# A change to a kernel

A Trainium2 kernel in raw Bass. Each change is traced through the code before it is run; then its result is given, and at the end why.

## The inputs

From the reference program:

~~~python
D_MODEL = 2048
BATCH = 1
SEQ = 512
DEPTH = 2
D_MIX = D_MODEL
BR = D_MIX // 4
CONV_A_WIDTH = 3
ATT_HEADS = 8
ATT_HEAD_DIM = BR // ATT_HEADS
DILATIONS = ((128, 1), (512, 4), (2048, 16))
BLK = 128
REL_BUCKETS = 32
REL_MAX_DIST = 2048
LRU_HEADS = 8
LRU_HEAD_DIM = BR // LRU_HEADS
CONV_C_WIDTH = 4
LRU_C = 8.0
S5_CH = 16
S5_GROUPS = BR // S5_CH
S5_STATE = 64
N_IN = 4 * BR + 4 * BR + 2 * BR + 2 * BR
ALPHA = (2 * DEPTH) ** 0.25
BETA = (8 * DEPTH) ** -0.25
LN_EPS = 1e-5
kernel_name = "hybrid_parallel_conv_dilattn_rglru_s5"
~~~

The reference program's inputs, by name, type and shape:

~~~text
x: float32 [1, 512, 2048]
c: float32 [1, 2048]
rel_bias: float32 [32, 8]
w_ada: float32 [2, 2048, 6144]
b_ada: float32 [2, 6144]
w_in: float32 [2, 2048, 6144]
conv_a: float32 [2, 3, 512]
conv_c: float32 [2, 4, 512]
conv_c_b: float32 [2, 512]
lru_wa: float32 [2, 8, 64, 64]
lru_ba: float32 [2, 512]
lru_wx: float32 [2, 8, 64, 64]
lru_bx: float32 [2, 512]
lru_lambda: float32 [2, 512]
s5_lam_re: float32 [2, 32, 64]
s5_lam_im: float32 [2, 32, 64]
s5_log_dt: float32 [2, 32]
s5_b_re: float32 [2, 32, 64, 16]
s5_b_im: float32 [2, 32, 64, 16]
s5_c_re: float32 [2, 32, 16, 64]
s5_c_im: float32 [2, 32, 16, 64]
s5_d: float32 [2, 512]
s5_w_glu: float32 [2, 512, 512]
s5_b_glu: float32 [2, 512]
w_out: float32 [2, 2048, 2048]
ln_g: float32 [2, 2048]
ln_b: float32 [2, 2048]
~~~

## The kernel

This version passes the check below. Parts that the changes do not touch are left out, as marked.

~~~python
import math
from contextlib import ExitStack
import numpy as np
import concourse.bass as bass
from concourse import mybir
F32 = mybir.dt.float32
F32R = mybir.dt.float32r
I32 = mybir.dt.int32
ALU = mybir.AluOpType
ACT = mybir.ActivationFunctionType
AX_X = mybir.AxisListType.X
P = 128
D = 2048
S = 512
DEPTH = 2
BR = D // 4
KT = D // P
CT = BR // P
ST = S // P
# ... lines 20 to 26 left out
ALPHA = (2 * DEPTH) ** 0.25
# ... lines 28 to 31 left out
LRU_C = 8.0
GELU_C = math.sqrt(2 / math.pi)
UNITS = ("d_u", "c_x", "q", "k", "v", "c_g", "d_g", "a_c", "a_x", "b_g", "a_g", "a_b")
COLUMN = dict(a_b=0, a_c=1, a_x=2, a_g=3, q=4, k=5, v=6, b_g=7, c_x=8, c_g=9, d_u=10, d_g=11)
HALF = 2 * len(UNITS)
KH = KT // 2
NRAW, NHL = 3, 2
# ... lines 39 to 44 stand in the diff
ADA_CHUNKS = (((0, 32), (1, 0)), ((1, 32),))
ADA_PLACES = 16
OWN_STEPS = (170, 169)
ROWS = {}
_n = 0
for _name, _rows in (("conv_a", 12), ("conv_c", 16), ("conv_c_b", 4), ("lru_ba", 4), ("lru_bx", 4),
                     ("lru_lambda", 4), ("s5_d", 4), ("s5_b_glu", 4), ("ln_g", 16), ("ln_b", 16),
# ... lines 52 to 60 left out
    def __init__(self, sem, per=0, first=0):
        self.sem, self.per, self.first, self.local = sem, per, first, 0
    def at(self, n, step=0):
        return step * self.per + (self.first + n)
# ... lines 65 to 78 left out
def trunk(nc, A, out):
    x_norm = nc.dram_tensor("x_norm_scratch", (S, D), F32, kind="Internal").ap()
    bias_row_d = nc.dram_tensor("bias_row_scratch", (HEADS, 640), F32, kind="Internal").ap()
    bias_d = nc.dram_tensor("bias_tile_scratch", (HEADS, P, S), F32, kind="Internal").ap()
    with ExitStack() as ctx:
# ... lines 84 to 87 left out
        op_hi = sb("op_hi", [P, KT, S], F32R)
        op_lo = sb("op_lo", [P, KT, S], F32R)
        y_t = sb("y_t", [P, KT, S])
# ... lines 91 to 96 left out
        work = sb("work", [P, 20, S])
# ... lines 98 to 111 left out
        ident = sb("ident", [P, P])
        ones = sb("ones", [P, P])
# ... lines 114 to 119 left out
        ada_t = sb("ada_t", [P, DEPTH, 48])
# ... lines 121 to 123 left out
        glu_hb = sb("glu_hb", [P, DEPTH, 4])
        hs = sb("hs", [P, 2, KT])
        gate1 = sb("gate1", [P, KT])
# ... lines 127 to 133 left out
        u_d, xc, q_t, k_t, v_t = (work[:, i, :] for i in range(5))
        u_swap = work[:, 17, :]
        s5_s = [work[:, 5 + i, :] for i in range(5)]
        s5_cc = s5_s[3][:, 0:256].rearrange("p (i g s) -> p i g s", i=2, g=2)
        s5_raw = s5_s[4][:, 0:256].rearrange("p (i s) -> p i s", i=4)
        w_glu = work[:, 5:9, :]
        v_s = work[:, 10, :].rearrange("p (k d) -> p k d", k=ST)
        prob = work[:, 11:14, :].rearrange("p a b -> p (a b)")
        lru_s = [work[:, 11 + i, :] for i in range(3)]
        p_t = [(work[:, 14, :], work[:, 15, :]), (q_t, k_t)]
        gx = work[:, 16:18, :]
        gt = work[:, 18:20, :]
        silu_d = late[:, :, :]
        ax = xp[:, 3:3 + S]
        gel = s5_s[3]
        gate_b = work[:, 0:4, :]
        scale_acc = [ada_acc[:, 0, :], ada_acc[:, 1, :], ada_acc[:, 2, :], work[:, 12, :]]
        glu_t = work[:, 14:18, :]
        ln_prev = work[:, 4:12, :].rearrange("p (i a) b -> p i (a b)", i=2)
        ln_last = [v.rearrange("p a b -> p (a b)") for v in (work[:, 14:18, :], ada_in[:, :, :])]
        out_hi = [w_hi[:, 0, :], w_hi[:, 1, :], w_hi_x[:, 0, :], w_hi_x[:, 1, :]]
        out_lo = [w_lo[:, 0, :], w_lo[:, 1, :], w_lo_x[:, 0, :], w_lo_x[:, 1, :]]
        def before(n):
            return BY_TOKENS if n == W_OUT - 1 else n + 1 - NHL
        def slot_of(n):
# ... lines 159 to 165 stand in the diff
        dt_row = late[0:16, 1, 2 * P:4 * P]
        j_int = late[:, 2, 0:TC].bitcast(I32)
        tmp = late[:, 3, 0:2 * P].rearrange("p (a l b) -> p a l b", a=8, l=DEPTH)
        pro_ring = [raw[:, i, :].rearrange("p (i n) -> p i n", i=2) for i in range(NRAW)]
        pro_ring += [ada_in[:, 0:2, :], ada_in[:, 2:4, :], bias_t[:, :, :],
                     rot[:, :, :, :].rearrange("p i q t -> p i (q t)")]
        pro_acc = [ada_acc[:, 0:2, :], work[:, 18:20, :]]
        P_AT = [0, 128, 384, 768]
        prob_of = [[prob[:, at:at + P * (t + 1)] for t, at in enumerate(P_AT)],
# ... lines 175 to 177 left out
        bank = [ctx.enter_context(nc.psum_tensor(f"bank{i}", [P, S], F32)) for i in range(8)]
# ... lines 179 to 191 left out
        x_io = signal("x_io")
# ... lines 193 to 199 left out
        for l in range(DEPTH):
# ... lines 201 to 257 left out
        x_v = A["x"].rearrange("b (s p) n -> p (b s) n", p=P)
        xn_v = x_norm.rearrange("(s p) n -> p s n", p=P)
# ... lines 260 to 265 left out
        def _(sp):
# ... lines 267 to 282 left out
            for a in range(4 * KT):
                chunk, k = a // KT, a % KT
# ... lines 285 to 287 left out
                if a == 10:
                    sp.wait_ge(bias_io.sem, 16)
                    for h in range(HEADS):
                        src = bass.AP(tensor=bias_row_d.tensor, offset=bias_row_d[h, 0:1].offset, ap=[[1, P], [1, S]])
                        sp.dma_start(work[:, h, :], src).then_inc(bias_io.sem, 16)
                if a == 12:
                    sp.dma_start(z, x_v).then_inc(x_io.sem, 16)
                if a >= PRO_RING:
                    sp.wait_ge(pro_used.sem, a - PRO_RING + 1)
                sp.dma_start(pro_ring[(a - 1) % PRO_RING],
                             w_ada_v[0, k, :, 0:4 * BR * 2].rearrange("p (i n) -> p i n", i=2)
                             [:, :, chunk * S:(chunk + 1) * S]).then_inc(pro_in[(a - 1) % PRO_RING].sem, 16)
            sp.wait_ge(bias_done.sem, HEADS)
            sp.dma_start(bias_d.rearrange("h p t -> p h t"), work[:, 8:16, :]).then_inc(bias_io.sem, 16)
            for l, s in enumerate(layers):
                if l == 0:
                    sp.wait_ge(pro_used.sem, 4 * KT - PRO_RING + NRAW)
                else:
                    sp.wait_ge(layers[l - 1].raw_used.sem, layers[l - 1].raw_used.at(W_OUT, CT))
# ... lines 307 to 325 left out
                def bias_loads(step):
                    if step:
                        sp.wait_ge(s.to_act.sem, s.to_act.at(2, step - 1))
                    elif l:
                        sp.wait_ge(layers[l - 1].mm_done.sem, layers[l - 1].mm_done.at(W_OUT, CT))
# ... lines 331 to 336 left out
                for step in range(CT):
                    for n in range(HALF):
# ... lines 339 to 343 left out
                        if step == 0 and n == NRAW - 1:
                            if l == 0:
                                sp.wait_ge(bias_io.sem, 16 * 10)
                                sp.wait_ge(pro_used.sem, 4 * KT)
# ... lines 348 to 350 left out
                        if step < CT - 1:
# ... lines 352 to 355 left out
                        for place in range(ADA_PLACES):
                            if max(3 * place // 2 + 1, 1 + place, 2 - step) == n:
                                for a in range(place * per_place, (place + 1) * per_place):
                                    of, part = ADA_CHUNKS[l][a // KT]
                                    ada_load(a, step, w_ada_v[of, a % KT, :, step * S + part * P:(step + 1) * S + part * P])
                    if step < CT - 1:
                        s5_loads(step + 1)
                def scale_pair(pair):
                    for a in (2 * pair, 2 * pair + 1):
# ... lines 365 to 397 stand in the diff
                        sp.dma_start(xn_v[:, t, :], z[:, t, :]).then_inc(x_io.sem, 16)
                else:
                    for t in range(ST):
                        sp.wait_ge(s.xn.sem, t + 1)
                        sp.dma_start(out_v[:, t, :], z[:, t, :]).then_inc(out_dma.sem, 16)
                    sp.wait_ge(out_dma.sem, 16 * ST)
        @block.gpsimd
        def _(pool):
            for sig in (*layers[0].from_one, *layers[1].from_one):
                pool.sem_inc(sig.sem, 1)
            pool.memset(ident[:, :], 0.0).then_inc(const_done.sem, 1)
# ... lines 409 to 411 left out
            pool.affine_select(out=ident[:, :], in_=ident[:, :], compare_op=ALU.not_equal, fill=1.0, base=0,
# ... lines 413 to 418 left out
            pool.memset(ones[:, :], 1.0).then_inc(const_done.sem, 1)
# ... lines 420 to 449 left out
            for l, s in enumerate(layers):
                pool.sem_inc(s.raw_used.sem, NRAW)
                def split_lo(n, step, ahead=0):
                    pool.wait_ge(s.neg_done.sem, s.neg_done.at(n + 1, step) + ahead * HALF)
                    pool.dma_start(w_lo[:, n % NHL, :], raw[:, n % NRAW, :], accum_op=ALU.add)\
                        .then_inc(s.lo_in[n % NHL].sem, 16)
                for k in range(KT):
# ... lines 457 to 459 left out
                    pool.wait_ge(s.op_hi.sem, k + 1)
                    pool.wait_ge(s.hf_done.sem, k + 1)
                    pool.tensor_tensor(op_lo[:, k, :], hf[:, k % 2, :], op_hi[:, k, :].bitcast(F32),
                                       ALU.subtract).then_inc(s.op_lo.sem, 1)
# ... lines 464 to 469 left out
        def _(act):
            act.wait_ge(setup_dve.sem, 1)
            act.activation(cond[:, :], ada_b[:, 0, 48:64], ACT.Tanh, scale=0.5).then_inc(setup_act.sem, 1)
# ... lines 473 to 476 left out
            act.activation(tmp[:, 0, :, :], tmp[:, 0, :, :], ACT.Tanh, scale=0.5).then_inc(setup_act.sem, 1)
            act.activation(tmp[:, 5, :, :], tmp[:, 1, :, :], ACT.Sin, scale=TWO_PI).then_inc(setup_act.sem, 1)
            act.activation(tmp[:, 6, :, :], tmp[:, 1, :, :], ACT.Sin, scale=TWO_PI / 2).then_inc(setup_act.sem, 1)
# ... lines 480 to 482 left out
            act.activation(tmp[:, 4, :, 0:4], tmp[:, 3, :, 0:4], ACT.Tanh, scale=0.5).then_inc(setup_act.sem, 1)
            for h in range(HEADS):
                act.wait_ge(bias_mm.sem, h + 1)
                act.activation(work[:, 8 + h, :], bank[3 + h % 4][:, :], ACT.Copy).then_inc(bias_done.sem, 1)
            for l, s in enumerate(layers):
                def split_hi(n, step, ahead=0):
                    slot = s.raw_in[n % NRAW]
                    act.wait_ge(slot.sem, slot.at(16 * (n // NRAW + 1), step) + ahead * slot.per)
                    act.wait_ge(s.hi_used.sem, s.hi_used.at(n + 1 - NHL, step) + ahead * HALF)
                    act.activation(w_hi[:, n % NHL, :], raw[:, n % NRAW, :], ACT.Copy).then_inc(s.hi_done.sem, 1)
                    act.wait_ge(s.mm_done.sem, s.mm_done.at(n + 1 - NHL, step) + ahead * HALF)
                    act.activation(w_lo[:, n % NHL, :], raw[:, n % NRAW, :], ACT.Copy, scale=-1.0)\
                        .then_inc(s.neg_done.sem, 1)
                for k in range(KT):
# ... lines 497 to 501 left out
                    if k >= 2:
                        act.wait_ge(s.op_lo.sem, k - 1)
                    scale, shift = hs[:, 0, k:k + 1], hs[:, 1, k:k + 1]
                    act.activation(op_hi[:, k, :], bank[3 + k % 4][:, :], ACT.Identity, scale=scale, bias=shift)\
                        .then_inc(s.op_hi.sem, 1)
                    act.activation(hf[:, k % 2, :], bank[3 + k % 4][:, :], ACT.Identity, scale=scale, bias=shift)\
                        .then_inc(s.hf_done.sem, 1)
                with act.Fori(0, CT) as ct:
                    def unit(name):
                        u = UNITS.index(name)
                        act.wait_ge(s.mm_done.sem, s.mm_done.at(2 * u + 2, ct))
                        return bank[u % 2][:, :], s.free[u % 2]
                    def copy(name, dst, scale=1.0):
                        ps, free = unit(name)
                        act.activation(dst, ps, ACT.Copy, scale=scale).then_inc(free.sem, 1)
                    def gate(name, i, use):
                        ps, free = unit(name)
                        act.wait_ge(s.gate_used[i].sem, s.gate_used[i].at(use, ct))
                        act.activation(gt[:, i, :], ps, ACT.Tanh, scale=0.5)
                        act.activation(gx[:, i, :], ps, ACT.Copy).then_inc(free.sem, 1)
                    def exps(h):
                        act.wait_ge(s.to_act.sem, s.to_act.at(2, ct))
                        for t in range(ST):
                            i = ST * h + t
                            e = act.activation(prob_of[h][t], prob_of[h][t], ACT.Exp, bias=soft[:, 1, i:i + 1],
                                               scale=1.0, accum_out=soft[:, 2, i:i + 1])
                        e.then_inc(s.from_act.sem, 1)
                    def p_copy(g):
# ... lines 530 to 532 left out
                        for h in range(2):
                            act.wait_ge(s.full[5 + h].sem, s.full[5 + h].at(1 + ST + g + 1, ct))
                            act.activation(p_t[h][g % 2][:, 0:n], bank[5 + h][:, 0:n], ACT.Copy).then_inc(s.p_copy.sem, 1)
                    def lru():
                        act.wait_ge(s.full[5].sem, s.full[5].at(1, ct))
                        act.wait_ge(s.full[6].sem, s.full[6].at(1, ct))
                        act.activation(lru_s[0], bank[5][:, :], ACT.Tanh, scale=0.5,
                                       bias=lru_c[:, l, bass.ds(ct + 4, 1)]).then_inc(s.free[5].sem, 1)
                        act.activation(lru_s[1], bank[6][:, :], ACT.Tanh, scale=0.5,
                                       bias=lru_c[:, l, bass.ds(ct + 8, 1)]).then_inc(s.free[6].sem, 1)
                        act.wait_ge(s.free[5].sem, s.free[5].at(1, ct))
                        act.activation(lru_s[0], lru_s[0], ACT.Tanh, scale=lru_c[:, l, bass.ds(ct, 1)],
                                       bias=lru_c[:, l, bass.ds(ct, 1)]).then_inc(s.act_own.sem, 1)
                        act.wait_ge(s.act_own.sem, s.act_own.at(1, ct))
                        act.activation(lru_s[2], lru_s[0], ACT.Sqrt).then_inc(s.from_act.sem, 1)
                    def rotation():
                        act.wait_ge(s.to_act.sem, s.to_act.at(1, ct))
                        act.activation(rot[:, 0, :, :], rot[:, 0, :, :], ACT.Sin, scale=TWO_PI)
                        act.activation(rot[:, 1, :, :], rot[:, 1, :, :], ACT.Sin, scale=-TWO_PI,
                                       bias=consts[:, 0:1]).then_inc(s.from_act.sem, 1)
# ... lines 553 to 555 left out
                    for n in range(2, HALF):
                        split_hi(n, ct)
                        if n == 3:
                            act.wait_ge(s.free[4].sem, s.free[4].at(0, ct))
                            ps, free = unit("d_u")
                            act.wait_ge(s.gate_used[1].sem, s.gate_used[1].at(0, ct))
# ... lines 562 to 565 left out
                        if n == 5:
                            act.wait_ge(s.step_end.sem, s.step_end.at(0, ct))
# ... lines 568 to 579 left out
                        if n == 14:
                            act.wait_ge(s.full[7].sem, s.full[7].at(s.full[7].per, ct))
                            act.wait_ge(s.pv_done.sem, s.pv_done.at(0, ct))
                            act.activation(work[:, 10, :], bank[7][:, :], ACT.Copy).then_inc(s.free[7].sem, 1)
# ... lines 584 to 592 left out
                        if n == 19:
                            copy("a_x", ax)
                        if n == 21:
                            gate("b_g", 0, 1)
                        if n == 23:
                            gate("a_g", 1, 1)
                    split_hi(0, ct, 1)
# ... lines 600 to 626 stand in the diff
                        .then_inc(s.std.sem, 1)
        @block.tensor
        def _(pe):
            def turn(out_, in_, sig):
                n = in_.shape[0]
                return pe.transpose(out_, in_, ident[0:n, 0:n]).then_inc(sig.sem, 1)
            pe.wait_ge(const_done.sem, 14)
            pe.wait_ge(row_dma.sem, 16 * 15 * DEPTH)
            for l in range(DEPTH):
# ... lines 636 to 639 left out
            for l in range(DEPTH):
                turn(bank[2][:, 16 * l:16 * (l + 1)], dt_row[:, P * l:P * (l + 1)], turned)
            pe.wait_ge(bias_io.sem, 16 * 9)
            for h in range(HEADS):
                if h >= 4:
                    pe.wait_ge(bias_done.sem, h - 3)
                pe.matmul(bank[3 + h % 4][:, :], flip[:, :], work[:, h, :], start=True, stop=True).then_inc(bias_mm.sem, 1)
            pe.wait_ge(bias_done.sem, HEADS)
            def channels(s, ks):
                for k in ks:
                    if k >= 4:
                        pe.wait_ge(s.hf_done.sem, k - 3)
                    for t in range(ST):
                        mm = pe.transpose(bank[3 + k % 4][:, P * t:P * (t + 1)], z[:, t, P * k:P * (k + 1)], ident[:, :])
                    mm.then_inc(s.h_bank.sem, 1)
            pe.wait_ge(x_io.sem, 16)
            for chunk in range(4):
                channels(layers[0], range(4 * chunk, 4 * chunk + 4))
                pe.wait_ge(pro_used.sem, KT * (chunk + 1))
                for j in range(8):
                    mm = pe.matmul(bank[7][:, j:j + 1], pro_acc[chunk % 2][:, j // 4, P * (j % 4):P * (j % 4 + 1)],
                                   ones[:, 0:1], start=True, stop=True)
                mm.then_inc(pro_sum.sem, 1)
            for l, s in enumerate(layers):
                pe.sem_inc(s.mm_done.sem, NHL)
                pe.sem_inc(s.hi_used.sem, NHL)
# ... lines 666 to 668 left out
                def lo_ready(n, step):
                    slot = s.lo_in[n % NHL]
                    pe.wait_ge(slot.sem, slot.at(16 * (n // NHL + 1), step))
                with pe.Fori(0, CT) as ct:
# ... lines 673 to 765 left out
                    def put(n, part, *args):
                        between[n].append(lambda: part(*args))
                    put(3, s5_turn)
                    put(6, lru_gates)
                    for q, (at_drive, at_output) in enumerate(((5, 9), (7, 12), (10, 16), (13, 19))):
                        put(at_drive, s5_drive, q)
                        put(at_output, s5_output, q)
                    for t, at in enumerate((9, 10, 12, 13)):
                        put(at, scores, t)
                    put(11, v_turn)
                    for g, (at_turn, at_weigh) in enumerate(((16, 18), (18, 20), (20, 22))):
# ... lines 777 to 779 left out
                    for n in range(HALF):
# ... lines 781 to 783 left out
                        pe.wait_ge(s.hi_done.sem, s.hi_done.at(n + 1, ct))
                        o = bank[u % 2][:, :]
                        for j in range(KH):
                            k, w = half * KH + j, slice(P * j, P * (j + 1))
                            if u == 0:
                                pe.wait_ge(s.op_lo.sem, k + 1)
                            pe.matmul(o, w_hi[:, n % NHL, w], op_hi[:, k, :], start=k == 0, stop=False)
                            mm = pe.matmul(o, w_hi[:, n % NHL, w], op_lo[:, k, :], start=False, stop=False)
                        mm.then_inc(s.hi_used.sem, 1)
                        lo_ready(n, ct)
                        for j in range(KH):
                            k, w = half * KH + j, slice(P * j, P * (j + 1))
                            mm = pe.matmul(o, w_lo[:, n % NHL, w], op_hi[:, k, :], start=False, stop=k == KT - 1)
                            if j == 0:
                                mm.then_inc(s.raw_used.sem, 1)
# ... lines 799 to 861 stand in the diff
                if l < DEPTH - 1:
                    pe.wait_ge(s.ada_used.sem, s.ada_used.at(4 * KT, CT))
                    pe.wait_ge(s.y_used.sem, 12)
                    for c in range(4):
                        for j in range(4):
                            mm = pe.matmul(bank[0][:, 4 * c + j:4 * c + j + 1], scale_acc[c][:, P * j:P * (j + 1)],
                                           ones[:, 0:1], start=True, stop=True)
                    mm.then_inc(s.scale_sum.sem, 1)
        def branch_loop(dve, l, s, line, own, tt, ts, stt, repeat):
            ADD, SUB, MUL = ALU.add, ALU.subtract, ALU.mult
            pr = {name: at for name, (at, _) in ROWS.items()}
            with dve.Fori(0, CT) as ct:
                counted = [s.own, s.to_act, s.p_norm, s.x_rot, s.xc_done, s.bb_done, s.step_end,
                           *s.gate_used, *s.free, s.ada_used]
# ... lines 876 to 879 left out
                def ada(*counts):
                    for _ in range(counts[l] if counts else 0):
                        a = pieces[0]
                        pieces[0] += 1
                        chunk, k = a // KT, a % KT
                        acc, src = ada_acc[:, chunk, :], ada_in[:, a % ADA_RING, :]
                        dve.wait_ge(s.ada_in[a % ADA_RING].sem, s.ada_in[a % ADA_RING].at(16 * (a // ADA_RING + 1), ct))
                        if k:
                            dve.wait_ge(s.ada_used.sem, s.ada_used.at(a, ct))
                            stt(acc, src, cond[:, k:k + 1], acc, MUL, ADD).then_inc(s.ada_used.sem, 1)
                        else:
                            ts(acc, src, cond[:, 0:1], MUL).then_inc(s.ada_used.sem, 1)
                def ada_read():
                    dve.wait_ge(s.full[5].sem, s.full[5].at(9, ct))
                    for i, (of, part) in enumerate(ADA_CHUNKS[l]):
                        to = bass.ds(ct * 4 + part, 4)
                        read = tt(ada_t[:, of, to], bank[5][:, 4 * i:4 * i + 4], ada_b[:, of, to], ADD)
# ... lines 897 to 1033 left out
                dve.wait_ge(x_io.sem, 16 * (1 + (ST if l else 0)))
# ... lines 1035 to 1061 left out
                dve.wait_ge(s.mm_done.sem, s.mm_done.at(HALF, ct))
# ... lines 1063 to 1075 left out
        def _(dve):
            line = Line(dve)
            def own(ins, sig):
                line(ins, sig)
                line.settle()
            def tt(o, a, b, op):
                return dve.tensor_tensor(o, a, b, op)
            def ts(o, a, s1, op0, s2=None, op1=None):
                if op1 is None:
                    return dve.tensor_scalar(o, a, s1, None, op0)
                return dve.tensor_scalar(o, a, s1, s2, op0, op1)
            def stt(o, a, sc, b, op0, op1):
                return dve.scalar_tensor_tensor(o, a, sc, b, op0, op1)
            def repeat(col, n):
                return col.unsqueeze(2).to_broadcast([col.shape[0], col.shape[1], n])
            ADD, SUB, MUL = ALU.add, ALU.subtract, ALU.mult
# ... lines 1092 to 1098 left out
            dve.wait_ge(row_dma.sem, 16 * 15 * DEPTH)
# ... lines 1100 to 1115 left out
            def preparation():
# ... lines 1117 to 1167 left out
                own(ts(glu_hb[:, :, :], par[:, :, r:r + 4], 0.5, MUL), sched)
            parameters()
            def conditioned(chunk):
                dve.wait_ge(pro_sum.sem, chunk + 1)
                w, sums = slice(4 * chunk, 4 * chunk + 4), bank[7]
                own(tt(hs[:, 1, w], sums[:, 0:4], ada_b[:, 0, w], ADD), sched)
                line(stt(hs[:, 0, w], sums[:, 4:8], 1.0, ada_b[:, 0, 16 + 4 * chunk:20 + 4 * chunk], ADD, ADD), first_hs)
            first_hs = Signal(layers[0].hs.sem, 0, 0)
            for chunk in range(4):
                acc = pro_acc[chunk % 2]
                for k in range(KT):
                    a = KT * chunk + k
                    if a == PREP_AT:
                        preparation()
                    if chunk and k == 6:
                        conditioned(chunk - 1)
                    dve.wait_ge(pro_in[(a - 1) % PRO_RING].sem, 16 * (a // PRO_RING + 1))
                    if k:
                        dve.wait_ge(pro_used.sem, a)
                        op = stt(acc, pro_ring[(a - 1) % PRO_RING], cond[:, k:k + 1], acc, MUL, ADD)
                    else:
                        op = ts(acc, pro_ring[(a - 1) % PRO_RING], cond[:, 0:1], MUL)
                    op.then_inc(pro_used.sem, 1)
            conditioned(3)
            for l, s in enumerate(layers):
                if l:
                    pre = Signal(s.pre.sem, 0, 0)
                    g, b = ROWS["ln_g"][0], ROWS["ln_b"][0]
                    dve.wait_ge(layers[l - 1].scale_sum.sem, 1)
                    own(tt(ada_t[:, l, 16:32], bank[0][:, 0:16], ada_b[:, l, 16:32], ADD), pre)
                    own(ts(hs[:, 0, :], ada_t[:, l, 16:32], 1.0, ADD), pre)
                    own(tt(hs[:, 1, :], par[:, l - 1, b:b + 16], hs[:, 0, :], MUL), pre)
                    own(tt(hs[:, 1, :], hs[:, 1, :], ada_t[:, l, 0:16], ADD), pre)
                    tt(hs[:, 0, :], par[:, l - 1, g:g + 16], hs[:, 0, :], MUL).then_inc(s.hs.sem, 1)
                dve.wait_ge(s.op_lo.sem, KT)
# ... lines 1203 to 1226 stand in the diff
                        dve.wait_ge(s.mm_done.sem, s.mm_done.at(before(n), CT))
                    tt(out_lo[slot_of(n)], raw[:, n % NRAW, :], out_hi[slot_of(n)].bitcast(F32), SUB)\
                        .then_inc(s.raw_used.sem, 1)
                def scale_pair(pair):
                    for a in (2 * pair, 2 * pair + 1):
                        c, k, ring = a // KT, a % KT, s.ada_in[a % ADA_RING]
                        src = ada_in[:, a % ADA_RING, :]
                        dve.wait_ge(ring.sem, ring.at(16 * (a // ADA_RING + 1), CT))
                        if k:
                            dve.wait_ge(s.ada_used.sem, s.ada_used.at(a, CT))
                            stt(scale_acc[c], src, cond[:, k:k + 1], scale_acc[c], MUL, ADD).then_inc(s.ada_used.sem, 1)
                        else:
                            ts(scale_acc[c], src, cond[:, 0:1], MUL).then_inc(s.ada_used.sem, 1)
                def normed(c, t):
                    w = slice(S * c, S * (c + 1))
                    own(tt(z[:, t, w], z[:, t, w], ln_prev[:, 0, w], MUL), post)
                    own(tt(z[:, t, w], z[:, t, w], ln_prev[:, 1, w], ADD), post)
                def evict(c, t):
                    w = slice(S * c, S * (c + 1))
                    if t < ST - 1:
                        dve.wait_ge(s.y_mm.sem, 3 * c + t + 1)
                    else:
                        dve.wait_ge(s.mm_done.sem, s.mm_done.at(8 * (c + 1), CT))
                    tt(mix, bank[4 * (c % 2) + t][:, :], gate_b[:, c, :], MUL).then_inc(s.y_used.sem, 1)
                    dve.wait_ge(s.y_used.sem, 4 * c + t + 1)
                    own(stt(z[:, t, w], z[:, t, w], ALPHA, mix, MUL, ADD), post)
# ... lines 1253 to 1263 stand in the diff
                        dve.wait_ge(s.z_in.sem, 16 * (ST + (2 if l else 0)))
                        if l:
                            for t in range(ST):
                                normed(0, t)
                    if at < ST and c >= 0:
                        evict(c, at)
                    elif l and at >= ST and c >= 0:
                        normed(c + 1, at - ST)
                    if l < DEPTH - 1:
                        scale_pair(n - 2)
                if l < DEPTH - 1:
                    for pair in range(W_OUT - 2, W_OUT):
                        scale_pair(pair)
# ... lines 1277 to 1279 left out
                for t in range(ST):
                    evict(3, t)
                    dve.wait_ge(s.std.sem, t + 1)
                    own(dve.reciprocal(mv[:, t, 3:4], mv[:, t, 2:3]), post)
                    if l < DEPTH - 1:
                        norm = ts(z[:, t, :], z[:, t, :], mv[:, t, 0:1], SUB, mv[:, t, 3:4], MUL)
                    else:
                        own(stt(z[:, t, :], z[:, t, :], mv[:, t, 0:1], ln_last[0], SUB, MUL), post)
                        norm = stt(z[:, t, :], z[:, t, :], mv[:, t, 3:4], ln_last[1], MUL, ADD)
# ... lines 1289 to 1305 left out
~~~

## The check

Each version is built for the chip and then run in the instruction-level simulator with its race detector on. The run must end, and the outputs must be finite and agree with the reference within bounds. A version can fail by a data race, a semaphore race, a deadlock, NaN or inf, wrong values, a read of memory that it has not written, or a refusal by the build. The simulator fills memory that was never written with NaN and refuses most reads of bytes that still belong to an earlier tile.

## Change 1, to the kernel above

~~~diff
--- before.py
+++ after.py
@@ -39,6 +39,10 @@
 FIRST_SPLIT = (12, 12)
 W_OUT = 32
 BY_TOKENS = 28
+OUT_K = (4, 5, 2, 3, 0, 1, 6, 7)
+AHEAD_OF_GLU = 6
+EARLY_K = [2 * kk + j for kk in OUT_K[:AHEAD_OF_GLU] for j in range(2)]
+OP_PLACE = {2 * kk + j: 2 * i + j for i, kk in enumerate(OUT_K) for j in range(2)}
 ADA_RING = 4
 PRO_RING = 7
 PREP_AT = 9
@@ -159,7 +163,7 @@
             return {29: 2, 30: 3}.get(n, n % NHL)
         mix = work[:, 13, :]
         hf = work[:, 16:18, :]
-        diag = work[:, 18:20, :]
+        diag = [work[:, i, :] for i in (18, 19, 10, 11)]
         brow = work[0:HEADS, 8:11, :].rearrange("p a b -> p (a b)")[:, 0:1280].rearrange("p (a b) -> p a b", a=2)
         rows = [late[:, 2 * l, P * l:P * l + 2 * P].rearrange("p (a b) -> p a b", a=2) for l in range(DEPTH)]
         flip, mask_row = late[:, 1, 0:P], late[0:32, 1, P:2 * P]
@@ -365,33 +369,34 @@
                         at = 16 * P + S * (a // KT)
                         ada_load(a, CT, w_ada_v[l + 1, a % KT, :, at:at + S])
                 for n in range(W_OUT):
-                    chunk, kk = n // 8, n % 8
+                    chunk, kk = n // 8, OUT_K[n % 8]
                     sp.wait_ge(s.raw_used.sem, s.raw_used.at(n + 1 - NRAW, CT))
                     sp.dma_start(raw[:, n % NRAW, :].rearrange("p (k n) -> p k n", k=2),
                                  w_out_v[l, :, 2 * kk:2 * kk + 2, chunk * S:(chunk + 1) * S])\
                         .then_inc(s.raw_in[n % NRAW].sem, 16)
-                    if l < DEPTH - 1 and (n < 2 or n >= 6):
-                        scale_pair(n if n < 2 else n - 4)
+                    if l < DEPTH - 1 and (n < 2 or n >= 4):
+                        scale_pair(n if n < 2 else n - 2)
                     if n == NRAW - 1:
                         sp.wait_ge(s.step_end.sem, s.step_end.at(0, CT))
                         sp.dma_start(w_glu, A["s5_w_glu"][l].rearrange("(k p) n -> p k n", p=P))\
                             .then_inc(s.glu_in.sem, 16)
-                    if 6 <= n < 6 + ST:
-                        if n == 6:
-                            sp.wait_ge(s.op_hi.sem, 2 * KT)
-                            sp.wait_ge(s.op_lo.sem, 2 * KT)
-                            if l:
-                                sp.wait_ge(x_io.sem, 16 * (1 + ST))
-                        sp.dma_start(z[:, n - 6, :], (xn_v if l else x_v)[:, n - 6, :]).then_inc(s.z_in.sem, 16)
+                    if n == 8:
+                        sp.wait_ge(s.op_hi.sem, 2 * KT)
+                        sp.wait_ge(s.op_lo.sem, 2 * KT)
+                        if l:
+                            sp.wait_ge(x_io.sem, 16 * (1 + ST))
+                        for t in range(ST):
+                            sp.dma_start(z[:, t, :], (xn_v if l else x_v)[:, t, :]).then_inc(s.z_in.sem, 16)
                     for i, name in ((0, "ln_g"), (1, "ln_b")):
-                        if l and n == 6 + ST + i:
+                        if l and n == 9 + i:
+                            sp.wait_ge(s.gb_mm.sem, 4)
                             sp.dma_start(ln_prev[:, i, :], A[name][l - 1].partition_broadcast(P))\
                                 .then_inc(s.z_in.sem, 16)
                         if l == DEPTH - 1 and n == 8 + ST + i:
                             sp.dma_start(ln_last[i], A[name][l].partition_broadcast(P))\
                                 .then_inc(s.ln_in.sem, 16)
                 if l < DEPTH - 1:
-                    for pair in range(W_OUT - 4, W_OUT):
+                    for pair in range(W_OUT - 2, W_OUT):
                         scale_pair(pair)
                     for t in range(ST):
                         sp.wait_ge(s.xn.sem, t + 1)
@@ -600,27 +605,40 @@
                     split_hi(1, ct, 1)
                     act.wait_ge(s.to_act.sem, s.to_act.at(3, ct))
                     act.activation(gel, gel, ACT.Tanh, scale=GELU_C).then_inc(s.from_act.sem, 1)
-                act.wait_ge(s.mm_done.sem, s.mm_done.at(0, CT))
-                act.wait_ge(s.step_end.sem, s.step_end.at(0, CT))
-                for k in range(12):
-                    act.activation(op_hi[:, k, :], y_t[:, k, :], ACT.Copy).then_inc(s.op_hi.sem, 1)
-                for m in range(4):
-                    act.wait_ge(s.glu_mm.sem, m + 1)
-                    act.activation(glu_t[:, m, :], bank[4 + m][:, :], ACT.Tanh, scale=0.5,
-                                   bias=glu_hb[:, l, m:m + 1]).then_inc(s.glu_t.sem, 1)
-                for c in range(4):
-                    act.wait_ge(s.gb_mm.sem, c + 1)
-                    act.activation(gate_b[:, c, :], bank[4 + c][:, :], ACT.Copy).then_inc(s.gb.sem, 1)
-                for m in range(4):
-                    act.wait_ge(s.d_done.sem, m + 1)
-                    act.activation(op_hi[:, 12 + m, :], y_t[:, 12 + m, :], ACT.Copy).then_inc(s.op_hi.sem, 1)
-                for n in range(2, W_OUT):
+                def split_out(n):
                     slot = s.raw_in[n % NRAW]
                     act.wait_ge(slot.sem, slot.at(16 * (n // NRAW + 1), CT))
                     if slot_of(n) < NHL:
                         act.wait_ge(s.hi_used.sem, s.hi_used.at(before(n), CT))
                         act.wait_ge(s.raw_used.sem, s.raw_used.at(before(n), CT))
                     act.activation(out_hi[slot_of(n)], raw[:, n % NRAW, :], ACT.Copy).then_inc(s.hi_done.sem, 1)
+                def late_op_hi(m):
+                    act.wait_ge(s.d_done.sem, m + 1)
+                    act.activation(op_hi[:, 12 + m, :], glu_t[:, m, :], ACT.Copy).then_inc(s.op_hi.sem, 1)
+                act.wait_ge(s.mm_done.sem, s.mm_done.at(0, CT))
+                for k in EARLY_K:
+                    if k == 8:
+                        act.wait_ge(s.gate_used[0].sem, s.gate_used[0].at(1, CT - 1))
+                    if k == 4:
+                        act.wait_ge(s.gate_used[0].sem, s.gate_used[0].at(2, CT - 1))
+                    if k == 0:
+                        act.wait_ge(s.gate_used[1].sem, s.gate_used[1].at(2, CT - 1))
+                    act.activation(op_hi[:, k, :], y_t[:, k, :], ACT.Copy).then_inc(s.op_hi.sem, 1)
+                for n in range(2, AHEAD_OF_GLU + NHL):
+                    split_out(n)
+                for m in range(4):
+                    act.wait_ge(s.glu_mm.sem, m + 1)
+                    act.activation(glu_t[:, m, :], bank[4 + m][:, :], ACT.Tanh, scale=0.5,
+                                   bias=glu_hb[:, l, m:m + 1]).then_inc(s.glu_t.sem, 1)
+                    if m:
+                        late_op_hi(m - 1)
+                for c in range(4):
+                    act.wait_ge(s.gb_mm.sem, c + 1)
+                    act.activation(gate_b[:, c, :], bank[4 + c][:, :], ACT.Copy).then_inc(s.gb.sem, 1)
+                    if c == 0:
+                        late_op_hi(3)
+                for n in range(AHEAD_OF_GLU + NHL, W_OUT):
+                    split_out(n)
                 for t in range(ST):
                     act.wait_ge(s.var.sem, t + 1)
                     act.activation(mv[:, t, 2:3], mv[:, t, 1:2], ACT.Sqrt, bias=consts[:, 1:2], scale=1.0)\
@@ -799,63 +817,80 @@
                         mm.then_inc(s.mm_done.sem, 1)
                         for part in between[n]:
                             part()
-                pe.wait_ge(s.glu_in.sem, 16)
-                pe.wait_ge(s.step_end.sem, s.step_end.at(0, CT))
-                for m in range(4):
-                    for k in range(4):
-                        mm = pe.matmul(bank[4 + m][:, :], w_glu[:, k, P * m:P * (m + 1)], y_t[:, 12 + k, :],
-                                       start=k == 0, stop=k == 3)
-                    mm.then_inc(s.glu_mm.sem, 1)
-                for c in range(4):
-                    pe.wait_ge(s.diag.sem, c + 1)
-                    pe.wait_ge(s.glu_t.sem, c + 1)
-                    pe.matmul(bank[4 + c][:, :], ones[:, :], diag[:, c % 2, :], start=True, stop=True)\
-                        .then_inc(s.gb_mm.sem, 1)
                 for b in range(4):
                     pe.wait_ge(s.free[b].sem, s.free[b].at(0, CT))
-                def out_mm(n, t, part):
-                    c, kk = n // 8, n % 8
+                def glu():
+                    pe.wait_ge(s.glu_in.sem, 16)
+                    pe.wait_ge(s.step_end.sem, s.step_end.at(0, CT))
+                    for m in range(4):
+                        for k in range(4):
+                            mm = pe.matmul(bank[4 + m][:, :], w_glu[:, k, P * m:P * (m + 1)], y_t[:, 12 + k, :],
+                                           start=k == 0, stop=k == 3)
+                        mm.then_inc(s.glu_mm.sem, 1)
+                def gate_rows():
+                    for c in range(4):
+                        pe.wait_ge(s.diag.sem, c + 1)
+                        pe.wait_ge(s.glu_t.sem, c + 1)
+                        pe.matmul(bank[4 + c][:, :], ones[:, :], diag[c], start=True, stop=True)\
+                            .then_inc(s.gb_mm.sem, 1)
+                def out_mm(n, t, x, w):
+                    c, i = n // 8, n % 8
                     for j in range(2):
-                        k = 2 * kk + j
-                        if part == "hi" and c == 0 and t == 0:
-                            pe.wait_ge(s.op_lo.sem, KT + k + 1)
-                        o, x_, w_ = bank[4 * (c % 2) + t][:, :], slice(P * t, P * (t + 1)), slice(S * j, S * (j + 1))
-                        if part == "hi":
-                            pe.matmul(o, op_hi[:, k, x_], out_hi[slot_of(n)][:, w_], start=k == 0, stop=False)
-                            mm = pe.matmul(o, op_lo[:, k, x_], out_hi[slot_of(n)][:, w_], start=False, stop=False)
-                        else:
-                            mm = pe.matmul(o, op_hi[:, k, x_], out_lo[slot_of(n)][:, w_], start=False, stop=k == KT - 1)
+                        k = 2 * OUT_K[i] + j
+                        if c == 0 and t == 0:
+                            ready = s.op_lo if x is op_lo else s.op_hi
+                            pe.wait_ge(ready.sem, KT + OP_PLACE[k] + 1)
+                        mm = pe.matmul(bank[4 * (c % 2) + t][:, :], x[:, k, P * t:P * (t + 1)],
+                                       w[slot_of(n)][:, S * j:S * (j + 1)],
+                                       start=i == 0 and j == 0 and x is op_hi and w is out_hi,
+                                       stop=i == 7 and j == 1 and w is out_lo)
                     return mm
-                for n in range(W_OUT):
-                    c, kk = n // 8, n % 8
-                    if n == 8:
-                        pe.wait_ge(s.gb.sem, 4)
-                    if n >= BY_TOKENS:
-                        continue
-                    pe.wait_ge(s.hi_done.sem, s.hi_done.at(n + 1, CT))
-                    for t in range(ST):
-                        if c >= 2 and kk == 0:
-                            pe.wait_ge(s.y_used.sem, 4 * (c - 2) + t + 1)
-                        mm = out_mm(n, t, "hi")
-                    mm.then_inc(s.hi_used.sem, 1)
-                    if n < 2:
+                def w_lo_ready(n):
+                    if n < NHL:
                         lo_ready(n, CT)
                     else:
                         pe.wait_ge(s.raw_used.sem, s.raw_used.at(n + 1, CT))
+                for n in range(BY_TOKENS):
+                    c, i = n // 8, n % 8
+                    if n == AHEAD_OF_GLU:
+                        glu()
+                        gate_rows()
+                    if n == 8:
+                        pe.wait_ge(s.gb.sem, 4)
+                    pe.wait_ge(s.hi_done.sem, s.hi_done.at(n + 1, CT))
+                    if n < NHL:
+                        for t in range(ST):
+                            out_mm(n, t, op_hi, out_hi)
+                        w_lo_ready(n)
+                        for t in range(ST):
+                            mm = out_mm(n, t, op_hi, out_lo)
+                        mm.then_inc(s.mm_done.sem, 1)
+                        for t in range(ST):
+                            mm = out_mm(n, t, op_lo, out_hi)
+                        mm.then_inc(s.hi_used.sem, 1)
+                        continue
                     for t in range(ST):
-                        mm = out_mm(n, t, "lo")
-                        if kk == 7 and t < ST - 1:
+                        if c >= 2 and i == 0:
+                            pe.wait_ge(s.y_used.sem, 4 * (c - 2) + t + 1)
+                        out_mm(n, t, op_hi, out_hi)
+                        mm = out_mm(n, t, op_lo, out_hi)
+                    mm.then_inc(s.hi_used.sem, 1)
+                    w_lo_ready(n)
+                    for t in range(ST):
+                        mm = out_mm(n, t, op_hi, out_lo)
+                        if i == 7 and t < ST - 1:
                             mm.then_inc(s.y_mm.sem, 1)
                     mm.then_inc(s.mm_done.sem, 1)
                 for t in range(ST):
                     for n in range(BY_TOKENS, W_OUT):
                         if t == 0:
                             pe.wait_ge(s.hi_done.sem, s.hi_done.at(n + 1, CT))
-                        mm = out_mm(n, t, "hi")
+                        out_mm(n, t, op_hi, out_hi)
+                        out_mm(n, t, op_lo, out_hi)
                     for n in range(BY_TOKENS, W_OUT):
                         if t == 0:
                             pe.wait_ge(s.raw_used.sem, s.raw_used.at(n + 1, CT))
-                        mm = out_mm(n, t, "lo")
+                        mm = out_mm(n, t, op_hi, out_lo)
                     if t < ST - 1:
                         mm.then_inc(s.y_mm.sem, 1)
                 mm.then_inc(s.mm_done.sem, W_OUT - BY_TOKENS)
@@ -1203,24 +1238,6 @@
                 dve.wait_ge(s.op_hi.sem, KT)
                 branch_loop(dve, l, s, line, own, tt, ts, stt, repeat)
                 post = Signal(s.post.sem, 0, 0)
-                own(ts(gate1[:, :], ada_t[:, l, 32:48], 1.0, ADD), post)
-                for c in range(4):
-                    if c >= 2:
-                        dve.wait_ge(s.gb_mm.sem, c - 1)
-                    tt(diag[:, c % 2, :].rearrange("p (a b) -> p a b", a=4),
-                       ident[:, :].unsqueeze(1).to_broadcast([P, 4, P]),
-                       repeat(gate1[:, 4 * c:4 * c + 4], P), MUL).then_inc(s.diag.sem, 1)
-                    for k in range(3 * c, 3 * c + 3):
-                        dve.wait_ge(s.op_hi.sem, KT + k + 1)
-                        tt(op_lo[:, k, :], y_t[:, k, :], op_hi[:, k, :].bitcast(F32), SUB).then_inc(s.op_lo.sem, 1)
-                dve.wait_ge(s.glu_mm.sem, 4)
-                for m in range(4):
-                    dve.wait_ge(s.glu_t.sem, m + 1)
-                    own(stt(glu_t[:, m, :], glu_t[:, m, :], 1.0, y_t[:, 12 + m, :], ADD, MUL), post)
-                    stt(y_t[:, 12 + m, :], glu_t[:, m, :], 0.25, silu_d[:, m, :], MUL, MUL).then_inc(s.d_done.sem, 1)
-                for k in range(12, 16):
-                    dve.wait_ge(s.op_hi.sem, KT + k + 1)
-                    tt(op_lo[:, k, :], y_t[:, k, :], op_hi[:, k, :].bitcast(F32), SUB).then_inc(s.op_lo.sem, 1)
                 def split_lo(n):
                     dve.wait_ge(s.hi_done.sem, s.hi_done.at(n + 1, CT))
                     if slot_of(n) < NHL:
@@ -1253,11 +1270,40 @@
                     own(dve.bn_stats(stats[:, t, c, :], z[:, t, w]), post)
                     if c == 3:
                         line(dve.bn_aggr(mv[:, t, 0:2], stats[:, t, :, :]), s.var)
+                def split_op(k):
+                    dve.wait_ge(s.op_hi.sem, KT + OP_PLACE[k] + 1)
+                    y = glu_t[:, k - 12, :] if k >= 12 else y_t[:, k, :]
+                    tt(op_lo[:, k, :], y, op_hi[:, k, :].bitcast(F32), SUB).then_inc(s.op_lo.sem, 1)
+                def gate_diag(c):
+                    tt(diag[c].rearrange("p (a b) -> p a b", a=4),
+                       ident[:, :].unsqueeze(1).to_broadcast([P, 4, P]),
+                       repeat(gate1[:, 4 * c:4 * c + 4], P), MUL).then_inc(s.diag.sem, 1)
+                def glu_out(m):
+                    dve.wait_ge(s.glu_t.sem, m + 1)
+                    own(stt(glu_t[:, m, :], glu_t[:, m, :], 1.0, y_t[:, 12 + m, :], ADD, MUL), post)
+                    stt(glu_t[:, m, :], glu_t[:, m, :], 0.25, silu_d[:, m, :], MUL, MUL).then_inc(s.d_done.sem, 1)
+                for k in EARLY_K[:4]:
+                    split_op(k)
                 for i in range(NHL):
                     dve.wait_ge(s.lo_in[i].sem, s.lo_in[i].at(16, CT))
                     dve.sem_inc(s.raw_used.sem, 1)
+                for k in EARLY_K[4:8]:
+                    split_op(k)
                 for n in range(2, W_OUT):
+                    if n == 8:
+                        for m in range(4):
+                            glu_out(m)
+                            if m:
+                                split_op(12 + m - 1)
+                        split_op(15)
                     split_lo(n)
+                    if n == 2:
+                        for k in EARLY_K[8:]:
+                            split_op(k)
+                    if n == 4:
+                        own(ts(gate1[:, :], ada_t[:, l, 32:48], 1.0, ADD), post)
+                        for c in range(4):
+                            gate_diag(c)
                     c, at = (n - 1) // 8 - 1, (n - 1) % 8
                     if n == 9:
                         dve.wait_ge(s.gb.sem, 4)
~~~

### Trace

1. The hunks in order.
   - Constants: OUT_K, AHEAD_OF_GLU, EARLY_K and OP_PLACE are added.
   - `diag` grows from two `work` slots to slots 18, 19, 10, 11.
   - SP: w_out rows follow OUT_K, scale pairs shift, `z` loads move to n == 8, and ln_prev loads move to n == 9, 10 behind gb_mm.
   - ACT: `step_end` is replaced by gate_used waits, splits 2..7 go ahead of the GLU, and `op_hi` 12..15 come from `glu_t`.
   - PE: GLU and gate rows run before n == 6, n < 2 gets a new matmul order, and start/stop change.
   - DVE: the removed block returns as split_op, gate_diag and glu_out.

2. Constants. EARLY_K = 8,9,10,11,4,5,6,7,0,1,2,3. OP_PLACE maps 8→0, 4→4, 0→8, 3→11 and 12..15 to themselves. ACT raises `op_hi` over EARLY_K and then m = 0..3, giving places 0..15. DVE raises `op_lo` over EARLY_K[:4], [4:8], [8:] and then 12..15, the same order. Waiting for KT+place+1 therefore names the right tile.

3. Does each weight meet its activation? SP loads rows 2*kk with kk = OUT_K[n % 8], and PE uses k = 2*OUT_K[i]+j. At n = 0 both use 8, 9; at n = 2 both use 4, 5; at n = 31 both use 14, 15. They agree.

4. PSUM groups. Start holds only for i == 0, j == 0, op_hi with out_hi, which is the first matmul of n = 0, 8, 16, 24 into each bank. One bank per t means no sibling group is cleared, which the Trainium skill's PSUM page warns about. Stop falls on i == 7, j == 1 with out_lo, issued last for n = 7 and n = 31. Each of the three products appears once per k in both the n < NHL form and the other.

5. Banks 0-3 are now written before `step_end`. The `free[b]` waits for b = 0..3 stand ahead of n = 0 and demand at(0, CT). Banks 4-7 keep `step_end` inside glu(). At c = 1 they wait `gb` 4, raised after ACT copied each bank. In gate_rows, bank 4+c is overwritten only after `glu_t` c+1, raised by ACT's read of that bank. These overwrites are ordered.

6. The first two out pieces. For n = 0 PE raises mm_done after op_hi·out_lo, with op_lo·out_hi still to come, then hi_used. DVE split_lo(2) waits mm_done at 1 and overwrites out_lo slot 0, whose last reader has finished. ACT split_out(2) waits hi_used at 1 before overwriting out_hi slot 0. Each semaphore covers its own buffer.

7. ACT's lost `step_end`. Suspicion: is `y_t` complete when ACT copies tiles 8-11, 4-7, 0-3? Waits are gate_used[0].at(1, CT-1), gate_used[0].at(2, CT-1) and gate_used[1].at(2, CT-1). `gate("b_g", 0, 1)` and `gate("a_g", 1, 1)` wait for use 1, so b's and a's consumption bring the count to 2, and the first use of gate 0 brings 1. The DVE instruction carrying these increments is left out. The names and counts match the tiles, and nothing printed contradicts the increment being on the y_t write. Other tasks of the old `step_end` wait: ACT's `glu_t` write is still behind it through glu_mm, and `op_hi` overwriting is behind mm_done at(0, CT).

8. Deadlock around the GLU. PE n = 5 needs hi_done 6 and raw_used 6. DVE split_lo(5) needs mm_done 4, from PE n = 3. ACT split_out(7) needs hi_used 6, from PE n = 5, and raw_used 6, from split_lo(5). DVE split_lo(7) needs mm_done 6, also n = 5. All precede glu(). glu() needs `glu_in`, issued by SP at n = 2. gate_rows needs `diag`, made by DVE at n = 4. None depends on PE n = 6.

9. The ACT/DVE handshake. ACT writes glu_t 0, then glu_t 1, then waits d_done 1. DVE runs glu_out(0), which needs count 1, then glu_out(1), which needs 2, then split_op(12), which needs op_hi KT+13 from late_op_hi(0). ACT writes glu_t 2 and runs late_op_hi(1); DVE runs glu_out(2). At the end ACT waits gb_mm 1 (PE needs glu_t 1 and diag 1), then late_op_hi(3) with d_done 4, then DVE's split_op(15). PE n = 6 waits op_hi KT+13 and op_lo KT+13, both reachable. The cycle does not close.

10. SP blocking at n == 8 on op_lo 2*KT. It has already issued raw 8 and pair 6. DVE reaches its n == 8 block after split_lo(7) and pair 5; raw 7 and pair 5 were issued at SP n = 7. Ring reuse: pair 4 at n = 6 needs pair 2 consumed at DVE n = 4; pair 6 needs pair 4 at DVE n = 6. Issued pairs are 0, 1, 2..29, then 30, 31, which matches DVE's n-2 and tail. Each is issued once.

11. `diag` memory. Slots 18, 19 are `gt`, consumed by DVE before. Slot 10 is `v_s`, read by PE's weighing; slot 11 holds prob and lru data. DVE writes at n == 4, after mm_done 1 of the out phase via split_lo(2), and PE completes matmuls in program order, so PE's loop reads are over. ln_prev covers slots 4..11, including diag 10, 11 and w_glu 5..8; its load now waits gb_mm 4, which follows every glu and gate matmul on PE.

12. `glu_t` as the final holder. ln_last[0] reuses slots 14..17, loaded at n = 12 behind raw_used at 10, that is split_lo(9). DVE issues that after split_op(15), which itself waited for ACT's last read. `z` loads wait for all op_hi and op_lo, so the y_t reads by ACT, DVE and, through glu_mm, PE are finished whatever `z` overlaps. `silu_d` lies in `late`, whose other printed uses are setup only.

13. Layer 1 at DVE n == 9 waits z_in 16*(ST+2). SP reaches n = 10 with raw_used at 8, from split_lo(7); gb_mm 4 needs only diag and glu_t. It is satisfied. `diag[c]` stays F32 in SBUF for DVE and PE, so operands remain legal.

14. Weighing: no fault was met. The riskiest new access is ACT reading y_t behind gate_used; `act.wait_ge(s.gate_used[1].sem, s.gate_used[1].at(2, CT - 1))` and its two companions close it as far as the printed lines show, with the incrementing line left out. The forecast is that the version passes.

Verdict before the run: it passes the check (chance of passing: 80 in 100).

### Result

The version passed the check. It also gave the right result on a Trainium2 chip.

## Why change 1 passed

A near version deadlocked:

~~~text
DeadlockException: Deadlock detected!
simulate(): machine quiescent with 19 timeline(s) still parked — deadlock:
  core 0 I-1751: parked on SemWait { wait: SyncWait { sync_type: semaphore, id: 239, ant_name: Some("op_hi_done_1"), wait_mode: sem_ge_imm, wait_value: Some(1), wait_reg: None }, receive_overhead_ns: 8 }
  core 0 I-2493: parked on SemWait { wait: SyncWait { sync_type: semaphore, id: 185, ant_name: Some("d_done_0"), wait_mode: sem_ge_imm, wait_value: Some(1), wait_reg: None }, receive_overhead_ns: 8 }
[cut]
~~~

From that version to this one:

~~~diff
--- before.py
+++ after.py
@@ -375,6 +375,6 @@
                                  w_out_v[l, :, 2 * kk:2 * kk + 2, chunk * S:(chunk + 1) * S])\
                         .then_inc(s.raw_in[n % NRAW].sem, 16)
-                    if l < DEPTH - 1 and (n < 2 or n >= 6):
-                        scale_pair(n if n < 2 else n - 4)
+                    if l < DEPTH - 1 and (n < 2 or n >= 4):
+                        scale_pair(n if n < 2 else n - 2)
                     if n == NRAW - 1:
                         sp.wait_ge(s.step_end.sem, s.step_end.at(0, CT))
@@ -397,5 +397,5 @@
                                 .then_inc(s.ln_in.sem, 16)
                 if l < DEPTH - 1:
-                    for pair in range(W_OUT - 4, W_OUT):
+                    for pair in range(W_OUT - 2, W_OUT):
                         scale_pair(pair)
                     for t in range(ST):
~~~

The tightest place is SP's block at n == 8, `sp.wait_ge(s.op_hi.sem, 2 * KT)` and then `sp.wait_ge(s.op_lo.sem, 2 * KT)`, which holds back every later SP load.

Layer 0's DVE ends each trip with `scale_pair(n - 2)`, so trip 7 needs pair 5. Only trip 8 runs `glu_out`, which releases ACT's last four `op_hi` copies, and the last `split_op` calls that complete `op_lo`. Pair 5 must therefore leave SP before that wait. `scale_pair(n if n < 2 else n - 2)` issues pair 5 at n = 7 and pair 6 at n = 8. Pair 6 reuses the ring places of pair 4, consumed in DVE trip 6, so it cannot close a cycle.

In the near version `n - 4` issues only pair 4 at n = 8, and pair 5 would come at n = 9. SP waits for `op_hi` at 2 * KT, the first of its two waits, DVE for pair 5, and ACT for `glu_out(0)`. The message prints that last wait: I-2493 on `d_done_0` at 1, which is `late_op_hi(0)`. I-1751 on `op_hi_done_1` is layer 1 waiting behind it. SP's and DVE's waits are likely among the 19 parked timelines, but the cut message does not print them.

The rule comes from the code: a queue that blocks must already have issued what its releaser consumes first.

The trace in hindsight. The forecast was right. Step 10 decided it: raw 7 and pair 5 go out at n = 7, before SP blocks, and the ring reuse and the total of 32 pairs recount correctly. Steps 8 and 9 close the rest of that cycle. Step 10 names only the `op_lo` wait: SP stops first at `op_hi`, whose last four counts also need `glu_out`. Step 14 named the `gate_used` reads of `y_t` as the riskiest access; the near run shows a deadlock at the place step 10 closed. Step 7 rested on the left-out increment lines; the simulator's pass leaves no race reported there, and the chip run gave the right result. Step 10's ring reuse also rests on the left-out body of `ada_load`.

To carry over. When a change moves a blocking wait on a load queue, list which loads the releasing engine consumes before it signals, and check by index that the queue issues all of them ahead of the wait.
